# A change to a kernel

A Trainium2 kernel in Tile. Each change is traced through the code before it is run; then its result is given, and at the end why.

## The inputs

From the reference program:

~~~python
D_MODEL = 1024
BATCH = 1
SEQ = 1024
DEPTH = 1
MEM_LEN = 256
EXPAND = 2
D_MIX = EXPAND * D_MODEL
GLA_HEADS = 4
GLA_HEAD_K = 128
GLA_HEAD_V = 256
GLA_KEY_WIDTH = GLA_HEADS * GLA_HEAD_K
GLA_VAL_WIDTH = GLA_HEADS * GLA_HEAD_V
GLA_LOWRANK = 16
GLA_GATE_TAU = 16.0
HGRN_HEADS = 4
HGRN_HEAD_DIM = 128
HGRN_WIDTH = HGRN_HEADS * HGRN_HEAD_DIM
LB_FLOOR = 1e-30
XATTN_HEADS = 4
XATTN_HEAD_DIM = 128
XATTN_WIDTH = XATTN_HEADS * XATTN_HEAD_DIM
SPLIT_SIZES = (GLA_KEY_WIDTH, GLA_KEY_WIDTH, GLA_VAL_WIDTH, GLA_LOWRANK,
               HGRN_WIDTH, HGRN_WIDTH, HGRN_WIDTH,
               XATTN_WIDTH,
               D_MIX)
D_IN_PROJ = 6160
CHUNK = 16
NORM_EPS = 1e-6
kernel_name = "hybrid_gla_hgrn2_memxattn_parallel_heads"
_drawn_inputs = setup_inputs
def setup_inputs(seed: int = 0) -> dict:
    key = jax.random.key(seed)
    ks = jax.random.split(key, 14)
    f32 = jnp.float32
    nrm = lambda k, shape, scale: (jax.random.normal(k, shape, f32) * scale).astype(f32)
    return {
        "x": nrm(ks[0], (BATCH, SEQ, D_MODEL), 1.0),
        "mem": nrm(ks[1], (BATCH, MEM_LEN, D_MODEL), 1.0),
        "norm_w": 1.0 + nrm(ks[2], (DEPTH, D_MODEL), 0.1),
        "w_in": nrm(ks[3], (DEPTH, D_MODEL, D_IN_PROJ), D_MODEL ** -0.5),
        "gla_w_gate_up": nrm(ks[4], (DEPTH, GLA_LOWRANK, GLA_KEY_WIDTH), GLA_LOWRANK ** -0.5),
        "gla_b_gate": nrm(ks[5], (DEPTH, GLA_KEY_WIDTH), 0.1),
        "gla_norm_w": 1.0 + nrm(ks[6], (DEPTH, GLA_HEAD_V), 0.1),
        "hgrn_lower_bounds": nrm(ks[7], (DEPTH, HGRN_WIDTH), 0.5),
        "hgrn_norm_w": 1.0 + nrm(ks[8], (DEPTH, HGRN_HEAD_DIM), 0.1),
        "mem_norm_w": 1.0 + nrm(ks[9], (DEPTH, D_MODEL), 0.1),
        "w_mem_kv": nrm(ks[10], (DEPTH, D_MODEL, 2 * XATTN_WIDTH), D_MODEL ** -0.5),
        "xattn_norm_w": 1.0 + nrm(ks[11], (DEPTH, XATTN_HEAD_DIM), 0.1),
        "w_out": nrm(ks[12], (DEPTH, D_MIX, D_MODEL), D_MIX ** -0.5),
        "final_norm_w": 1.0 + nrm(ks[13], (D_MODEL,), 0.1),
    }
def setup_inputs(seed=0):
    import zlib
    import numpy as np
    out = dict(_drawn_inputs(seed))
    spreads = {}
    factors = {'gla_b_gate': 3.395}
    for name, (base, spread) in spreads.items():
        noise = np.random.default_rng([zlib.crc32(name.encode()), seed]).standard_normal(out[name].shape)
        drawn = base * np.exp(spread * noise) if base else spread * noise
        out[name] = __import__('jax').numpy.asarray(drawn.astype(out[name].dtype))
    for name, factor in factors.items():
        out[name] = (out[name] * factor).astype(out[name].dtype)
    return out
~~~

## The kernel

This version passes the check below. Parts that the changes do not touch are left out, as marked.

~~~python
from contextlib import ExitStack
import concourse.bass as bass
import concourse.tile as tile
from concourse import mybir
from concourse.masks import make_identity
F32 = mybir.dt.float32
F32R = mybir.dt.float32r
BF16 = mybir.dt.bfloat16
I32 = mybir.dt.int32
U32 = mybir.dt.uint32
U8 = mybir.dt.uint8
AF = mybir.ActivationFunctionType
ALU = mybir.AluOpType
AX = mybir.AxisListType
PSUM = bass.MemoryType.PSUM
P = 128
S = 1024
D = 1024
M = 256
KT = D // P
NB = S // P
HALF = S // 2
RANK = 16
EPS = 1e-6
AUX = 1536
QSCALE = 128 ** -0.5
LB_FLOOR = 1e-30
TAU = 16.0
WCOL = 1024
EARLY = 8
LO_ON_DVE = (0, 1, 4)
# ... lines 32 to 34 left out
DECAY_MIN_G = 2.0 ** -40
# ... lines 36 to 38 left out
GQ, GK, GV, GLR, HQ, HF, HI, XQ, GATE = 0, 512, 1024, 2048, 2064, 2576, 3088, 3600, 4112
V_NW, V_MNW, V_B, V_LB, V_GN, V_HN, V_XN = 0, 8, 16, 20, 24, 26, 27
# ... lines 41 to 43 left out
    kind, n = group
# ... lines 45 to 52 left out
    for kind, n in GROUPS:
# ... lines 54 to 71 left out
class Trunk:
    def __init__(self, tc, ctx, args, robust):
# ... lines 74 to 76 left out
        self.cp = ctx.enter_context(tc.tile_pool(name=tag + "c", bufs=1))
        self.sp = ctx.enter_context(tc.tile_pool(name=tag + "s", bufs=2))
        self.pp = ctx.enter_context(tc.tile_pool(name=tag + "pp", bufs=3, space=PSUM))
# ... lines 80 to 84 left out
        self.bg, self.tail = [], []
        self.sg_bufs = 2 if robust else 4
        self.o_bufs = 4 if robust else 5
    def t(self, tag, shape, dtype=F32, bufs=None):
        return self.sp.tile(shape, dtype, tag=tag, name=tag, **({"bufs": bufs} if bufs else {}))
    def c(self, name, shape, dtype=F32):
        return self.cp.tile(shape, dtype, tag=name, name=name)
    def ps(self, tag, shape):
        pool = self.pp if tag == "pp" else self.pa
        return pool.tile(shape, F32, tag=tag, name=tag)
# ... lines 95 to 110 left out
        hi = self.t("whi", [P, WCOL], F32R, bufs=3)
        lo = self.t("wlo", [P, WCOL], F32R, bufs=3)
        nc.scalar.copy(hi[:, :n], st[:, :n])
        eng = nc.vector if i in LO_ON_DVE else nc.gpsimd
# ... lines 115 to 140 left out
        hi, lo, n = self.ready.pop(i)
# ... lines 142 to 147 left out
    def split(self, to, x, eng):
        self.nc.scalar.copy(to[0], x)
        eng.tensor_tensor(to[1], x, to[0].bitcast(F32), op=ALU.subtract)
    def mm3(self, out, lhs, rhs, first, last):
        mm = self.nc.tensor.matmul
        mm(out, lhs[0], rhs[0], start=first, stop=False)
        mm(out, lhs[0], rhs[1], start=False, stop=False)
        mm(out, lhs[1], rhs[0], start=False, stop=last)
# ... lines 156 to 161 left out
        for _ in range(3):
# ... lines 163 to 178 left out
        nc.scalar.activation(out, tmp, AF.Exp, scale=-0.5)
# ... lines 180 to 183 left out
    def factors(self, sm, col, n):
        nc = self.nc
        acc = self.ps("pp", [P, HALF])
        for b in range(n):
            nc.tensor.matmul(acc[:, b : b + 1], sm[:, b * P : (b + 1) * P], self.ones[:, :1], start=True, stop=True)
        self.rsqrt_act(col[:, :n], acc[:, :n], col[:, 4 : 4 + n])
    def spread(self, ps, col, n):
        nc = self.nc
        diag = self.t("h", [P, HALF], bufs=2)
        for b in range(n):
            nc.vector.tensor_scalar(diag[:, b * P : (b + 1) * P], self.ident, col[:, b : b + 1], None, op0=ALU.mult)
        nc.tensor.matmul(ps, self.ones, diag[:, : n * P], start=True, stop=True)
    def warm(self, n):
        ps = self.ps("pp", [P, HALF])
        for _ in range(n):
# ... lines 199 to 201 left out
        self.ident = self.c("ident", [P, P])
        self.ones = self.c("ones", [P, P])
        self.glr = [self.c(f"glr{i}", [P, 96], F32R) for i in range(2)]
        self.vec = self.c("vec", [P, NVEC])
        self.small = self.c("small", [P, 16])
        self.eps = self.c("eps", [P, 1])
        self.tiny = {k: self.c("tiny" + k, [P, 64]) for k in "GH"}
        self.memT = [self.t("qk", [P, 4, M], bufs=4) for _ in range(2)]
# ... lines 210 to 277 left out
        gt = self.t("aux", [P, AUX], bufs=1)[:, :P]
# ... lines 279 to 291 left out
    def load_x(self, h, i):
        ks, sl = slice(4 * i, 4 * i + 4), slice(h * HALF, (h + 1) * HALF)
        self.nc.sync.dma_start(self.acc[:, ks, sl], self.a["xT"][:, ks, sl])
    def norm_x(self, h):
        nc = self.nc
        sl = slice(h * HALF, (h + 1) * HALF)
        sm = self.t("g", [P, HALF], bufs=2)
# ... lines 299 to 305 left out
        self.sm = sm
    def norm_x_factors(self):
        self.col = self.t("rs_r", [P, 8])
# ... lines 309 to 311 left out
        sl = slice(h * HALF, (h + 1) * HALF)
# ... lines 313 to 316 left out
        rb = self.ps("sc", [P, HALF])
# ... lines 318 to 328 left out
        mhi = [self.t("mh", [P, 2, M], F32R, bufs=4) for _ in range(4)]
        mlo = [self.t("ml", [P, 2, M], F32R, bufs=4) for _ in range(4)]
        hi = lambda k: mhi[k // 2][:, k % 2]
        lo = lambda k: mlo[k // 2][:, k % 2]
        sm = self.t("h", [P, M], bufs=2)
        rb = self.t("o", [P, M], bufs=self.o_bufs)
        col = self.c("col", [P, 8])
# ... lines 336 to 347 left out
        def scales():
            ps = self.ps("sc", [P, M])
            self.factors(sm, col, 2)
            self.spread(ps, col, 2)
            nc.scalar.copy(rb, ps)
        self.mk = self.t("v", [P, 8, M], bufs=1)
        self.mv = self.mk[:, 4:8].rearrange("p (a b) m -> p a (b m)", a=2)
        def key(i):
            def f():
                whi, wlo = self.w_next()
                if i % 2 == 0:
                    held.append(self.ps("tr" if i else "oT", [P, 2, M]))
                ps = held[i // 2][:, i % 2]
                for k in range(KT):
                    self.mm3(ps, (whi[:, k], wlo[:, k]), (hi(k), lo(k)), k == 0, k == KT - 1)
            return f
        accs, held = [], []
# ... lines 365 to 391 left out
        def part(h, q):
            def f():
                if h == 0 and q == 0:
                    st["w"] = self.w_next()
                if q == 0:
                    st["ps"] = self.ps("pp", [P, HALF])
                whi, wlo = st["w"]
                sl = slice(h * HALF, (h + 1) * HALF)
                for k in range(4 * q, 4 * q + 4):
                    w = (whi[k], wlo[k]) if isinstance(whi, list) else (whi[:, k], wlo[:, k])
                    self.mm3(
                        st["ps"], w, (self.hhi[:, k, sl], self.hlo[k // 2][:, k % 2, sl]), k == 0, k == KT - 1
                    )
                if q == 1:
                    evac(st["ps"], h)
            return f
# ... lines 408 to 416 left out
                ps = self.ps("pp", [P, HALF])
# ... lines 418 to 453 left out
        tr = self.ps("tr", [P, 512])
# ... lines 455 to 463 left out
                ps = self.ps("pp", [P, HALF])
# ... lines 465 to 492 left out
        sl = slice(h * HALF, (h + 1) * HALF)
        view = lambda x: x.rearrange("p (c h t) -> p c h t", h=2, t=64)
        gb, qb, kb = view(g["g"][s][h]), view(g["EQ"][s][:, sl]), view(g["EK"][s][:, sl])
        if h == 0:
            g.setdefault("T", {})[s] = self.t("T", [P, 2, NB], bufs=4)
        tt = g["T"][s][:, :, 4 * h : 4 * h + 4]
        tiny = self.tiny[g["kind"]]
# ... lines 500 to 522 left out
        kb = k.rearrange("p (c h t) -> p c h t", h=2, t=64)
        r = self.t("rng", [P, 4])
        nc.vector.tensor_reduce(r[:, 0:1], kb[:, :, 0], axis=AX.XY, op=ALU.max, apply_absolute_value=True)
        nc.vector.tensor_reduce(r[:, 1:2], g["T"][s], axis=AX.XY, op=ALU.min)
# ... lines 527 to 532 left out
        sc = [self.t(f"scr{s}", [P, 4, P], bufs=2) for _ in range(2)]
        tt = self.t("T", [P, 2, NB], bufs=4)
# ... lines 535 to 573 left out
                    ps = self.ps("sc", [P, 512])
# ... lines 575 to 594 left out
        first = []
# ... lines 596 to 628 left out
        first, second = [], []
# ... lines 630 to 670 left out
                    nc.vector.tensor_tensor(g["Q"][s][:, sl], ps, g["Q"][s][:, sl], op=ALU.mult)
# ... lines 672 to 687 left out
        cs = slice(c * P, (c + 1) * P)
        if g["kind"] == "X":
            g.setdefault("p", {})[c] = p = [self.t(n, [P, M], bufs=2) for n in ("kT", "S")]
            sc = self.ps("sc", [P, 2, M])
# ... lines 692 to 701 left out
                nc.tensor.matmul(sc[:, s], g["Q"][s][:, cs], self.mk[:, 2 * g["n"] + s], start=True, stop=True)
# ... lines 703 to 713 left out
            sc = self.ps("sc", [P, 2, P])
# ... lines 715 to 736 left out
            tr = self.ps("tr", [P, 2, P])
# ... lines 738 to 746 left out
    def step_T(self, g, c):
        if g["kind"] != "X":
            return
        nc = self.nc
        p = g["p"].pop(c)
        pT = [self.t("Y", [P, 2, P], bufs=2) for _ in range(2)]
        tr = self.ps("tr", [P, 2, 2, P])
        for s in range(2):
            for m in range(2):
                nc.tensor.transpose(tr[:, s, m], p[s][:, m * P : (m + 1) * P], self.ident)
        for s in range(2):
            nc.vector.tensor_copy(pT[s], tr[:, s])
        g.setdefault("pT", {})[c] = pT
    def by_parts(self, g):
        return g["kind"] == "G" and not self.robust
    def step_B(self, g, c):
        nc = self.nc
        cs = slice(c * P, (c + 1) * P)
        nh = 1 if g["kind"] == "G" else 2
# ... lines 766 to 773 left out
        else:
# ... lines 775 to 785 left out
                    nc.tensor.matmul(o[:, s], g["Q"][s][:, cs], g["S"][:, s], start=False, stop=True)
            if c < NB - 1:
                kT = g["kT"].pop(c)
                kv = self.ps("kv", [P, nh, w])
# ... lines 790 to 797 left out
                for s in range(nh):
                    T = g["T"][s]
                    T1, T2 = T[:, 0, c + 1 : c + 2], T[:, 1, c : c + 1]
# ... lines 801 to 810 left out
                        nc.vector.tensor_scalar(Y[:, s], g["S"][:, s], T2, None, op0=ALU.mult)
# ... lines 812 to 816 left out
        if c % 4 == 0:
            g["ss"] = self.t("ss", [P, 4, nh])
            g["o"] = {}
        osb = self.t("o", [P, nh, w], bufs=self.o_bufs)
        junk = self.t("junk", [P, 256], BF16, bufs=1)
        for s in range(nh):
            nc.scalar.activation(
                junk[:, s * w : (s + 1) * w], o[:, s], AF.Square, accum_out=g["ss"][:, c % 4, s : s + 1]
            )
        nc.vector.tensor_copy(osb, o)
# ... lines 827 to 832 stand in the diff
        w = 256 // nh
        n = 4 * nh
        os, ss, sums = g["o"], g["ss"], g["sum"][half] if g["kind"] == "X" else None
        sg = g["sg"]
        def norm():
            a = self.t("rs_a", [P, 8])
            r = self.t("rs_r", [P, 8])
            sv = ss.rearrange("p b h -> p (b h)")
            if g["kind"] == "X":
# ... lines 842 to 849 left out
            if g.get("last") and half:
# ... lines 851 to 854 left out
            if g["kind"] == "X":
                nc.vector.tensor_tensor(r, r, iv, op=ALU.mult)
# ... lines 857 to 863 stand in the diff
                for b in range(4):
                    ob = os[b].rearrange("p h w -> p (h w)")
                    nc.tensor.transpose(oT[:, b * P : (b + 1) * P], ob[:, e * P : (e + 1) * P], self.ident)
                col = {"G": V_GN + e, "H": V_HN, "X": V_XN}[g["kind"]]
                lo = self.t("ml", [P, HALF], F32R, bufs=4)
                hi = self.t("mh", [P, HALF], F32R, bufs=4)
                x = self.t("h", [P, HALF], bufs=2)
                nc.vector.scalar_tensor_tensor(
                    x, oT, self.vec[:, col : col + 1], sg[e, half], op0=ALU.mult, op1=ALU.mult
                )
                nc.scalar.copy(hi, x)
                eng = nc.vector if g.get("last") and half else nc.gpsimd
# ... lines 876 to 879 left out
    def gate_units(self, g):
        nc = self.nc
        g["sg"] = {}
        parts = []
        for e in range(2):
            def evac(ps, h, e=e):
                t = self.t("sg", [P, HALF], bufs=self.sg_bufs)
                nc.scalar.activation(t, ps, AF.Silu)
                g["sg"][e, h] = t
            parts.append(self.proj(evac))
        a, b = parts
        return a[:2] + b[:2], a[2:] + b[2:]
# ... lines 892 to 895 left out
            def f():
                if not st:
                    st[0], st[1] = self.w_next(), self.w_next()
                whi, wlo = st[h]
                ps = self.ps("pp", [P, HALF])[:, : c1 - c0]
                for e in range(2):
                    hi, lo = g["m"][e, b // 4]
                    sl = slice((b % 4) * P, (b % 4 + 1) * P)
                    self.mm3(ps, (hi[:, sl], lo[:, sl]), (whi[:, e, c0:c1], wlo[:, e, c0:c1]), e == 0, e == 1)
                dst = self.acc[:, b, h * HALF + c0 : h * HALF + c1]
                nc.vector.tensor_tensor(dst, dst, ps, op=ALU.add)
# ... lines 907 to 911 left out
        def square(b, i):
            def f():
                c0, c1 = cuts(b)[i : i + 2]
                if i == 0 and (b % 2 == 0 or b >= solo):
                    fin[b] = self.t("fss", [P, 2, 3])
                ss = fin[b][:, 0] if b in fin else fin[b - 1][:, 1]
                junk = self.t("sg", [P, HALF], bufs=self.sg_bufs)
                nc.scalar.activation(
                    junk[:, : c1 - c0], self.acc[:, b, c0:c1], AF.Square, accum_out=ss[:, i : i + 1]
                )
            return f
# ... lines 923 to 957 left out
    def run(self):
# ... lines 959 to 961 left out
        mem = self.memory()
# ... lines 963 to 970 left out
        def second_half():
            self.norm_x_apply(1)
            for i in range(2):
                nc.sync.dma_start(self.acc[:, 4 * i : 4 * i + 4], self.a["x"][:, 4 * i : 4 * i + 4])
# ... lines 975 to 1045 left out
        last = self.out_units(groups[-1], True)
# ... lines 1047 to 1052 left out
    def verdict(self):
# ... lines 1054 to 1056 left out
        ps = self.ps("pp", [P, HALF])
        nc.tensor.matmul(ps[:1, :NFLAG], self.ones[:, :1], self.gd, start=True, stop=True)
        nc.vector.tensor_reduce(cnt[:, 0:1], ps[:1, :NFLAG], axis=AX.X, op=ALU.add)
# ... lines 1060 to 1062 left out
LAYOUT = PLAN + [("v", GV, 256, 0, 4), ("v", GV, 256, 4, 4), ("glr",)]
SCRATCH = 512
NSLOT = 5
# ... lines 1066 to 1071 stand in the diff
        self.dp = ctx.enter_context(tc.tile_pool(name="fd", bufs=1, space=DRAM))
        self.ops, self.loads, self.raws = [], [], {}
        self.n_prep = self.n_load = self.live = 0
        self.slots = {}
    def load(self, entry, j):
        self.loads.append((entry, j))
        return len(self.loads) - 1
# ... lines 1079 to 1090 stand in the diff
            self.issue(self.n_load)
    def prepare(self, i):
        nc = self.nc
        raw, need, sub, free, make = self.ops[i]
        while self.n_load <= need:
            self.issue(self.n_load)
        if sub:
            d, a, b = (self.raws[j] for j in sub)
            nc.vector.tensor_tensor(d, a, b, op=ALU.subtract)
        if make:
            self.slots[i] = make(self.raws[raw])
        else:
            hi = self.t("whi", [P, HALF], F32R, bufs=NSLOT)
# ... lines 1104 to 1111 stand in the diff
        self.n_prep = i + 1
        self.live += 1
    def w(self, i, k):
        while self.n_prep <= i:
# ... lines 1116 to 1123 stand in the diff
        self.live -= 1
    def a_tile(self, dtype=F32R):
# ... lines 1126 to 1133 stand in the diff
        self.ones = self.c("ones", [P, P])
        self.vec = self.c("vec", [P, NVEC])
        self.small = self.c("small", [P, 16])
# ... lines 1137 to 1161 stand in the diff
        self.gcol = 0
        self.scm = [self.c(f"scm{i}", [P, 2, P]) for i in range(2)]
        mf = self.t("h", [P, P], bufs=2)
        nc.vector.memset(mf, 1.0)
        nc.gpsimd.affine_select(
            mf, mf, pattern=[[1, P]], compare_op=ALU.is_ge, fill=0.0, base=0, channel_multiplier=-1
# ... lines 1168 to 1183 left out
    def norm_x(self, h):
        nc = self.nc
        sm = self.t("acc", [P, HALF], bufs=3)
        for k in range(KT):
            if k == 0:
                nc.scalar.square(sm, self.x[h][0])
            else:
                sq = self.t("sg", [P, HALF], bufs=self.sg_bufs)
                nc.scalar.square(sq, self.x[h][k])
                nc.vector.tensor_tensor(sm, sm, sq, op=ALU.add)
        self.sm = sm
    def halves(self, name, x, eng):
# ... lines 1196 to 1255 stand in the diff
        def key(i):
            def f():
# ... lines 1258 to 1292 stand in the diff
        mm(out, lhs[0], rhs[1], start=False, stop=False, skip_group_check=skip)
        mm(out, lhs[1], rhs[0], start=False, stop=last, skip_group_check=skip)
    def pair(self, c1, c2, ev):
        nc, add = self.nc, self.add
        b11, b12 = self.load(("in", c1), 0), self.load(("in", c2), 0)
        b22, b21 = self.load(("in", c2), 1), self.load(("in", c1), 1)
        base = add(b11)
        add(b11, b12, (b11, b12, b11))
# ... lines 1301 to 1325 left out
        def part(p, q):
            def f():
                if p == 0 and q == 0:
                    st["ps"] = [self.ps("pp", [P, HALF]) for _ in range(3)]
                if q == 0:
                    st["w"] = self.w(base + p, 4)
                whi, wlo = st["w"]
                name, bank = prods[p]
                for k in (2 * q, 2 * q + 1):
                    self.mm3(
                        st["ps"][bank],
                        (whi[:, k], wlo[:, k]),
                        self.A[name][k],
# ... lines 1339 to 1341 left out
                    )
                if q == 1:
                    self.w_done(base + p)
# ... lines 1345 to 1350 stand in the diff
        c, d = (self.load(("v", col, 256, 4, 4), j) for j in range(2))
        base = add(a)
        add(b)
# ... lines 1354 to 1358 left out
        def part(p, j):
            def f():
                if p == 0 and j == 0:
                    g["v"] = self.t("v", [P, NB, 256], bufs=1)
                    st["ps"] = [self.ps(t, [P, 2, 256]) for t in ("o", "kv", "sc", "tr")]
                whi, wlo = self.w(base + p, 2)
                name = ("A11" if j < 2 else "S1") if p < 2 else "A12" if p < 4 else "A22"
                for i in range(2):
                    sl = slice((2 * j + i) % 4 * P, ((2 * j + i) % 4 + 1) * P)
                    for k in range(2):
                        hi, lo = self.A[name][2 * (p % 2) + k]
                        first, last = p == 0 and i == k == 0, (p == 3 or p == 5) and i == k == 1
# ... lines 1371 to 1396 left out
        base = self.add(r, make=pack(0))
        self.add(r, make=pack(1))
        self.add(r, free=(r,), make=pack(2))
# ... lines 1400 to 1403 left out
                ps = self.ps("pp", [P, HALF])
# ... lines 1405 to 1431 left out
    def gates_gla(self, g, n):
        nc = self.nc
        def part(h):
            def f():
# ... lines 1436 to 1444 left out
                ps = self.ps("pp", [P, HALF])
                sl = slice(h * HALF, (h + 1) * HALF)
                nc.tensor.matmul(ps, self.wup[:, n * P : (n + 1) * P], self.glrT[:, sl], start=True, stop=True)
                bias = self.vec[:, V_B + n : V_B + n + 1]
                gt = g["EQ"][0][:, sl]
                a = self.t("h", [P, HALF], bufs=2)
                nc.scalar.activation(a, ps, AF.Abs, bias=bias)
                nc.scalar.activation(gt, ps, AF.Relu, bias=self.nbias[:, n : n + 1], scale=-1.0)
                with self.tc.issue_after(g["set"]):
# ... lines 1454 to 1463 stand in the diff
        qb, kb = view(g["EQ"][s][:, h * HALF : (h + 1) * HALF]), view(ek)
        if s not in g.setdefault("T", {}):
            g["T"][s] = self.t("T", [P, 2, NB], bufs=4)
        tt = g["T"][s][:, :, 4 * h : 4 * h + 4]
        tiny = self.tiny[g["kind"]]
        def scans():
            nc.vector.memset(kb[:, :, 0, 63:64], 1.0)
            for c in range(4):
                nc.vector.tensor_tensor_scan(qb[:, c, 1], qb[:, c, 1], tiny, 1.0, op0=ALU.mult, op1=ALU.max)
                nc.vector.tensor_tensor_scan(
                    kb[:, c, 0, 0:63][:, ::-1],
                    qb[:, c, 0, 1:64][:, ::-1],
                    tiny[:, :63],
                    1.0,
                    op0=ALU.mult,
                    op1=ALU.max,
                )
            nc.vector.tensor_tensor(tt[:, 0], kb[:, :, 0, 0], qb[:, :, 0, 0], op=ALU.mult)
            nc.vector.tensor_copy(tt[:, 1], qb[:, :, 1, 63])
        return [
            scans,
            lambda: nc.vector.reciprocal(qb[:, :, 0], kb[:, :, 0]),
            lambda: nc.vector.reciprocal(kb[:, :, 1], qb[:, :, 1]),
        ]
    def plus(self, out, ps, u):
        self.nc.vector.tensor_tensor(out, ps, u, op=ALU.add)
    def summed(self, ps, u):
        if u is None:
            return ps
# ... lines 1493 to 1499 stand in the diff
            for i in range(2):
                if g["Q"][i] is None:
                    g["Q"][i] = self.t("qk", [P, S], bufs=4)
            out = g["Q"][e][:, h * HALF : (h + 1) * HALF]
            if u is None:
# ... lines 1505 to 1511 stand in the diff
        c = GATE + P * etiles((g["kind"], g["n"]))
        def ev(e, h, ps, u):
            t = g["sg"][e, h] = self.t("sg", [P, HALF], bufs=self.sg_bufs)
            if u is not None:
                self.plus(t, ps, u)
            nc.scalar.activation(t, ps if u is None else t, AF.Silu)
        return self.pair(c, c + P, ev)
    def qk_units(self, g, n):
        nc = self.nc
        done = []
        def ev(e, h, ps, u):
            t = (g["Q"], g["K"])[e][0][:, h * HALF : (h + 1) * HALF]
            nc.vector.tensor_tensor(t, self.summed(ps, u), t, op=ALU.mult)
            done.append(e)
            if e == 1 and done.count(1) == 2:
                self.check_range(g, 0, g["K"][0])
        return self.pair(GQ + P * n, GK + P * n, ev)
    def hq_units(self, g, n):
        nc = self.nc
        def ev(e, h, ps, u):
            t = g["Q"][e][:, h * HALF : (h + 1) * HALF]
            nc.vector.tensor_tensor(t, self.summed(ps, u), t, op=ALU.mult)
        return self.pair(HQ + P * 2 * n, HQ + P * (2 * n + 1), ev)
    def hf_units(self, g, n):
# ... lines 1536 to 1538 left out
        def ev(s, h, ps, u):
# ... lines 1540 to 1545 left out
            col = 2 * n + s
            lm, lr = self.lb_max[:, col : col + 1], self.lb_rest[:, col : col + 1]
            sl = slice(h * HALF, (h + 1) * HALF)
            gt, k, ek = g["EQ"][s][:, sl], g["K"][s][:, sl], g["EK"][:, (j % 2) * HALF : (j % 2 + 1) * HALF]
# ... lines 1550 to 1558 left out
            self.bg += self.decays(g, s, h, ek) + [keys]
        return self.pair(HF + P * 2 * n, HF + P * (2 * n + 1), ev)
    def split_q(self, g, c):
        if not hasattr(self, "qs"):
            t = self.t("wup", [P, HALF], F32R, bufs=1).rearrange("p (i s t) -> p i s t", i=2, s=2)
            self.qs = t[:, 0], t[:, 1]
# ... lines 1565 to 1570 stand in the diff
        nc = self.nc
        e0 = etiles((g["kind"], g["n"]))
        base = len(self.ops)
        for h in range(2):
            for j in range(2):
                r = self.load(("out", e0, h), j)
                self.add(r, free=(r,))
# ... lines 1578 to 1588 left out
        def unit(n, c0=0, c1=HALF):
            h, b = order[n]
            def f():
# ... lines 1592 to 1594 left out
                ps = self.ps("pp", [P, HALF])[:, : c1 - c0]
                for e in range(2):
                    hi, lo = g["m"][e, b // 4]
# ... lines 1598 to 1614 left out
        def square(b, i):
            def f():
                c0, c1 = cuts(b)[i : i + 2]
                if i == 0 and (b % 2 == 0 or b >= solo):
                    fin[b] = self.t("fss", [P, 2, 3])
                ss = fin[b][:, 0] if b in fin else fin[b - 1][:, 1]
                junk = self.t("sg", [P, HALF], bufs=self.sg_bufs)
                h = c0 // HALF
                x = acc[h, b][:, c0 - h * HALF : c1 - h * HALF]
                nc.scalar.activation(junk[:, : c1 - c0], x, AF.Square, accum_out=ss[:, i : i + 1])
            return f
# ... lines 1626 to 1661 left out
    def loop(self, g, fill):
# ... lines 1663 to 1670 left out
        for c in range(NB):
# ... lines 1672 to 1678 left out
            if pend and c > 3:
                pend.pop(0)()
            self.background()
        self.tail = self.step_C(g, 1)
    def run(self):
# ... lines 1684 to 1703 stand in the diff
            if i >= 1:
                if i >= 2:
                    n, kind = g["n"], g["kind"]
                    if kind == "G":
                        u = self.glr_units() if n == 0 else []
                        u += self.gates_gla(g, n) + self.v_units(g, GV + 256 * n)
                        u += self.gate_units(g) + self.qk_units(g, n)
                    else:
                        u = self.hf_units(g, n) + self.v_units(g, HI + 256 * n)
                        u += self.gate_units(g) + self.hq_units(g, n)
                    first.append(u)
# ... lines 1715 to 1733 stand in the diff
                self.background()
            self.loop(g, fill[i])
        for i, f in enumerate(last):
            f()
            if self.tail and (i == 0 or i >= 6):
                self.tail.pop(0)()
        assert self.gcol == NFLAG and self.n_prep == len(self.ops), (self.gcol, self.n_prep, len(self.ops))
# ... lines 1741 to 1812 left out
~~~

## The check

Each version is built for the chip and then run in the instruction-level simulator with its race detector on. The run must end, and the outputs must be finite and agree with the reference within bounds. A version can fail by a data race, a semaphore race, a deadlock, NaN or inf, wrong values, a read of memory that it has not written, or a refusal by the build. The simulator fills memory that was never written with NaN and refuses most reads of bytes that still belong to an earlier tile. Tile gives a tile its slot at its first write; tiles of one tag take their slots in the order in which the code first writes them, while other ready work may be reordered; a deadlock over slots is found when the kernel is built. The race detector takes semaphore waits and drains, with what follows from them, as order. Queue order serves between TensorE's matmuls and transposes, except in the row-tile case below; on another engine it does not order a compute instruction's write after an earlier compute instruction's read, whatever the distance. It also counts as data races, when nothing orders them, two engines on one PSUM bank and 32-partition quadrant, reads included; two matmuls from different row tiles of one tiling mode into one bank and quadrant; and two Pool instructions in which different Q7 cores both read or both write the same 16 partitions, the cores being counted from each operand's start partition. A wait on an engine's compute instruction covers its earlier compute instructions. Most reads of SBUF or PSUM bytes last written under another tensor's name are refused, padding included.

## Change 1, to the kernel above

~~~diff
--- before.py
+++ after.py
@@ -827,6 +827,8 @@
         g["o"][c % 4] = osb
     def eps_of(self, g):
         return EPS
+    def scale_o(self, x, r):
+        self.nc.vector.tensor_scalar(x, x, r, None, op0=ALU.mult)
     def step_C(self, g, half):
         nc = self.nc
         nh = 1 if g["kind"] == "G" else 2
@@ -857,7 +859,7 @@
             for b in range(4):
                 for s in range(nh):
                     i = b * nh + s
-                    nc.vector.tensor_scalar(os[b][:, s], os[b][:, s], r[:, i : i + 1], None, op0=ALU.mult)
+                    self.scale_o(os[b][:, s], r[:, i : i + 1])
         def gate(e):
             def f():
                 oT = self.ps("oT", [P, HALF])
@@ -1066,6 +1068,7 @@
 NRAW = 5
 LOOKAHEAD = 2
 DRAM = bass.MemoryType.DRAM
+CAP_G = TAU * 40 * 0.6931471805599453
 class Fast(Trunk):
     def __init__(self, tc, ctx, args):
         super().__init__(tc, ctx, args, False)
@@ -1079,12 +1082,12 @@
     def add(self, raw, need=None, sub=None, free=(), make=None):
         self.ops.append((raw, raw if need is None else need, sub, free, make))
         return len(self.ops) - 1
-    def issue(self, i, tag="wst", bufs=NRAW):
-        entry, j = self.loads[i]
+    def fetch_w(self, t, entry, j):
         n = P if entry[0] == "glr" else HALF
-        t = self.t(tag, [P, HALF], bufs=bufs) if tag == "wst" else self.a_tile(F32)
         self.nc.sync.dma_start(t[:, :n], self.a["w"][LAYOUT.index(entry), :, j * HALF : j * HALF + n])
-        self.raws[i] = t
+        return t
+    def issue(self, i):
+        self.raws[i] = self.fetch_w(self.t("wst", [P, HALF], bufs=NRAW), *self.loads[i])
         self.n_load = i + 1
     def prefetch(self):
         while self.n_load < len(self.loads) and len(self.raws) < NRAW:
@@ -1104,8 +1107,7 @@
             lo = self.t("wlo", [P, HALF], F32R, bufs=NSLOT)
             x = self.raws[raw]
             nc.scalar.copy(hi, x)
-            eng = nc.vector if i in self.on_dve else nc.gpsimd
-            eng.tensor_tensor(lo, x, hi.bitcast(F32), op=ALU.subtract)
+            nc.vector.tensor_tensor(lo, x, hi.bitcast(F32), op=ALU.subtract)
             self.slots[i] = (hi, lo)
         for j in free:
             del self.raws[j]
@@ -1116,8 +1118,7 @@
             self.prepare(self.n_prep)
         while self.n_prep < min(i + 1 + LOOKAHEAD, len(self.ops)) and self.live < NSLOT:
             self.prepare(self.n_prep)
-        if self.n_prep > 16:
-            self.prefetch()
+        self.prefetch()
         return [t.rearrange("p (k n) -> p k n", k=k) for t in self.slots[i]]
     def w_done(self, i):
         del self.slots[i]
@@ -1126,8 +1127,7 @@
         return self.cp.tile([P, HALF], dtype, tag="A", name="A", bufs=56)
     def load_x(self, h, ks):
         for k in ks:
-            t = self.x[h][k] = self.a_tile(F32)
-            self.nc.sync.dma_start(t, self.a["xT"][:, k, h * HALF : (h + 1) * HALF])
+            self.nc.sync.dma_start(self.x[h][k], self.a["xT"][:, k, h * HALF : (h + 1) * HALF])
     def setup(self):
         nc = self.nc
         self.ident = self.c("ident", [P, P])
@@ -1137,25 +1137,29 @@
         self.eps = self.c("eps", [P, 1])
         self.tiny = {k: self.c("tiny" + k, [P, 64]) for k in "GH"}
         self.memT = [self.t("qk", [P, 4, M], bufs=4) for _ in range(2)]
-        self.x = [[None] * KT for _ in range(2)]
         nc.scalar.dma_start(self.vec, self.a["vec"])
         self.act_set("natural_log_exp_and_others")
-        early = lambda a, b: [self.issue(i, "A") for i in range(a, b)]
-        for i in range(4):
-            nc.sync.dma_start(self.memT[i // 2][:, 2 * (i % 2) : 2 * (i % 2) + 2], self.a["memT"][:, 2 * i : 2 * i + 2])
-            if i == 0:
-                early(0, 2)
-        early(2, 8)
-        self.load_x(0, range(4))
-        early(8, 10)
-        self.load_x(0, range(4, 8))
-        early(10, 16)
-        self.load_x(1, range(8))
+        self.mw = {(name, i, j): self.a_tile(F32) for name in ("mk", "mv") for i in range(4) for j in range(2)}
+        self.x = [[self.a_tile(F32) for _ in range(KT)] for _ in range(2)]
+        def mem_w(name, *idx):
+            for i in idx:
+                for j in range(2):
+                    self.fetch_w(self.mw[name, i, j], (name, i), j)
+        def mem_t(*idx):
+            for i in idx:
+                nc.sync.dma_start(
+                    self.memT[i // 2][:, 2 * (i % 2) : 2 * (i % 2) + 2], self.a["memT"][:, 2 * i : 2 * i + 2]
+                )
+        mem_t(0)
+        mem_w("mk", 0)
+        mem_t(1, 2, 3)
+        mem_w("mk", 1, 2, 3)
+        self.mw_mv = mem_w
         make_identity(nc, self.ident)
         nc.vector.memset(self.ones, 1.0)
         self.warm(12)
         nc.vector.memset(self.eps, EPS)
-        nc.vector.memset(self.tiny["G"], DECAY_MIN_G)
+        nc.vector.memset(self.tiny["G"], CAP_G)
         nc.vector.memset(self.tiny["H"], DECAY_MIN)
         self.mask = self.c("mask", [P, P], U32)
         self.gd = self.c("gd", [P, NFLAG])
@@ -1196,60 +1200,69 @@
         hi, lo = self.a_tile(), self.a_tile()
         self.split((hi, lo), x, eng)
         self.A.setdefault(name, []).append((hi, lo))
-    def norm_x_apply(self, h):
+    def norm_scale(self, h, ks):
+        nc = self.nc
+        for k in ks:
+            t = self.x[h][k]
+            nc.vector.scalar_tensor_tensor(
+                t, t, self.vec[:, V_NW + k : V_NW + k + 1], self.rb, op0=ALU.mult, op1=ALU.mult
+            )
+    def norm_spread(self):
+        self.rb = self.ps("sc", [P, HALF])
+        self.spread(self.rb, self.col, 4)
+    def first_half(self):
+        nc = self.nc
+        self.A = {}
+        self.norm_spread()
+        self.norm_scale(0, range(4, 8))
+        for k in range(4, 8):
+            self.halves("A12", self.x[0][k], nc.gpsimd)
+        self.norm_scale(0, range(4))
+        for k in range(4):
+            self.halves("A11", self.x[0][k], nc.vector)
+    def second_half(self):
         nc = self.nc
         x, y = self.x
-        rb = self.ps("sc", [P, HALF])
-        self.spread(rb, self.col, 4)
-        def scale(k):
-            t = self.x[h][k]
-            nc.vector.scalar_tensor_tensor(t, t, self.vec[:, V_NW + k : V_NW + k + 1], rb, op0=ALU.mult, op1=ALU.mult)
-        if h == 0:
-            self.A = {}
-            for k in range(KT):
-                scale(k)
-                self.halves("A11" if k < 4 else "A12", x[k], nc.vector if k % 2 else nc.gpsimd)
-            return
+        self.norm_spread()
+        self.norm_scale(1, range(4, 8))
+        self.norm_scale(1, range(4))
         for k in range(4):
-            scale(k)
-            scale(k + 4)
             t = self.t("h", [P, HALF], bufs=2)
-            nc.vector.tensor_tensor(t, x[k], y[k], op=ALU.subtract)
-            nc.vector.tensor_tensor(y[k], y[k], y[k + 4], op=ALU.add)
-            self.halves("S1", y[k], nc.gpsimd)
-            self.halves("A22", y[k + 4], nc.gpsimd)
-            nc.vector.tensor_tensor(y[k], y[k], x[k], op=ALU.subtract)
-            self.halves("S2", y[k], nc.vector)
-            self.halves("S3", t, nc.gpsimd)
-            t = self.t("h", [P, HALF], bufs=2)
-            nc.vector.tensor_tensor(t, x[k + 4], y[k], op=ALU.subtract)
-            self.halves("S4", t, nc.vector)
+            nc.vector.tensor_tensor(t, y[k], y[k + 4], op=ALU.add)
+            self.halves("S1", t, nc.vector)
+            self.halves("A22", y[k + 4], nc.vector if k % 2 else nc.gpsimd)
+            nc.vector.tensor_tensor(y[k + 4], t, x[k], op=ALU.subtract)
+    def more_sums(self):
+        nc = self.nc
+        x, y = self.x
+        s4 = {}
+        for k in range(4):
+            self.halves("S2", y[k + 4], nc.vector)
+            s4[k] = self.t("h", [P, HALF], bufs=2) if k == 3 else y[k + 4]
+            nc.vector.tensor_tensor(s4[k], x[k + 4], y[k + 4], op=ALU.subtract)
+            nc.vector.tensor_tensor(y[k], x[k], y[k], op=ALU.subtract)
+        for k in range(4):
+            self.halves("S3", y[k], nc.vector)
+        for k in range(4):
+            self.halves("S4", s4[k], nc.vector)
     def memory(self):
         nc = self.nc
-        mhi = [self.t("mh", [P, 2, M], F32R, bufs=4) for _ in range(4)]
-        mlo = [self.t("ml", [P, 2, M], F32R, bufs=4) for _ in range(4)]
-        hi = lambda k: mhi[k // 2][:, k % 2]
-        lo = lambda k: mlo[k // 2][:, k % 2]
+        mm = nc.tensor.matmul
+        scaled = [self.t("mh", [P, 2, M], bufs=4) for _ in range(4)]
+        x_ = lambda k: self.memT[k // 4][:, k % 4]
+        xs = lambda k: scaled[k // 2][:, k % 2]
         sm = self.t("acc", [P, M], bufs=3)
         rb = self.t("o", [P, M], bufs=self.o_bufs)
         col = self.c("col", [P, 8])
         for k in range(KT):
-            x, w = self.memT[k // 4][:, k % 4], self.vec[:, V_MNW + k : V_MNW + k + 1]
-            nc.scalar.activation(hi(k), x, AF.Copy, scale=w)
-            nc.vector.scalar_tensor_tensor(lo(k), x, w, hi(k).bitcast(F32), op0=ALU.mult, op1=ALU.subtract)
+            nc.vector.tensor_scalar(xs(k), x_(k), self.vec[:, V_MNW + k : V_MNW + k + 1], None, op0=ALU.mult)
         for k in range(KT):
-            x = self.memT[k // 4][:, k % 4]
             if k == 0:
-                nc.scalar.square(sm, x)
+                nc.scalar.square(sm, x_(k))
             else:
                 sq = self.t("h", [P, M], bufs=2)
-                nc.scalar.square(sq, x)
+                nc.scalar.square(sq, x_(k))
                 nc.vector.tensor_tensor(sm, sm, sq, op=ALU.add)
-        def scales():
-            ps = self.ps("sc", [P, M])
-            self.factors(sm, col, 2)
-            self.spread(ps, col, 2)
-            nc.scalar.activation(rb, ps, AF.Copy, scale=QSCALE)
         self.mk = self.t("v", [P, 2, 4, M], F32R, bufs=1)
         self.mv = self.t("aux", [P, 2, HALF], bufs=1)
         accs, held = [], []
@@ -1258,35 +1271,34 @@
                 if i % 2 == 0:
                     held.append(self.ps("tr" if i else "oT", [P, 2, M]))
                 ps = held[i // 2][:, i % 2]
-                for j in range(2):
-                    whi, wlo = self.w(2 * i + j, 4)
-                    for k in range(4):
-                        kk = 4 * j + k
-                        self.mm3(ps, (whi[:, k], wlo[:, k]), (hi(kk), lo(kk)), kk == 0, kk == KT - 1)
-                    self.w_done(2 * i + j)
+                for k in range(KT):
+                    w = self.mw["mk", i, k // 4][:, (k % 4) * P : (k % 4 + 1) * P]
+                    mm(ps, w, xs(k), start=k == 0, stop=k == KT - 1)
             return f
         def val(i):
             def f():
                 if not accs:
                     accs.extend([self.ps(t, [P, HALF]) for t in ("o", "kv")])
-                for kk in range(2):
-                    k = 2 * i + kk
-                    w = [t[:, 0] for t in self.w(8 + k, 1)]
+                for j in range(2):
+                    k = 2 * i + j
                     for b in range(2):
-                        sl = slice(b * P, (b + 1) * P)
-                        self.mm3(accs[b], (hi(k)[:, sl], lo(k)[:, sl]), w, k == 0, k == KT - 1)
-                    self.w_done(8 + k)
-                if i == 0:
-                    scales()
-                    for j in range(4):
-                        t = self.t("h", [P, M], bufs=2)
-                        nc.vector.tensor_tensor(t, held[j // 2][:, j % 2], rb, op=ALU.mult)
-                        self.split((self.mk[:, 0, j], self.mk[:, 1, j]), t, nc.vector)
+                        mm(accs[b], xs(k)[:, b * P : (b + 1) * P], self.mw["mv", i, j], start=k == 0, stop=k == KT - 1)
                 if i == 3:
                     for b in range(2):
                         nc.scalar.activation(self.mv[:, b], accs[b], AF.Copy, scale=col[:, b : b + 1])
             return f
-        return [key(i) for i in range(4)] + [val(i) for i in range(4)]
+        def scales():
+            ps = self.ps("sc", [P, M])
+            self.factors(sm, col, 2)
+            self.spread(ps, col, 2)
+            nc.scalar.activation(rb, ps, AF.Copy, scale=QSCALE)
+        def finish(j):
+            def f():
+                t = self.t("h", [P, M], bufs=2)
+                nc.vector.tensor_tensor(t, held[j // 2][:, j % 2], rb, op=ALU.mult)
+                self.split((self.mk[:, 0, j], self.mk[:, 1, j]), t, nc.vector)
+            return f
+        return [key(i) for i in range(4)], [val(i) for i in range(4)], scales, [finish(j) for j in range(4)]
     def mm3(self, out, lhs, rhs, first, last, skip=False):
         mm = self.nc.tensor.matmul
         mm(out, lhs[0], rhs[0], start=first, stop=False, skip_group_check=skip)
@@ -1345,6 +1357,34 @@
                     after(p)
             return f
         return [part(p, q) for p in range(7) for q in range(2)]
+    def pair_direct(self, c1, c2, ev):
+        nc, add = self.nc, self.add
+        b11, b21, b12, b22 = (self.load(("in", c), j) for c in (c1, c2) for j in range(2))
+        base = add(b21)
+        add(b22)
+        add(b11)
+        add(b12)
+        add(b21, None, (b21, b21, b11), (b11, b21))
+        add(b22, None, (b22, b22, b12), (b12, b22))
+        ps = {}
+        def part(n, q):
+            h, e = n // 4, n % 2
+            i = (0, 1, 2, 3, 2, 3, 4, 5)[n]
+            name = ("A12", "A11", "S1", "A22")[n // 2]
+            first, last = n % 4 < 2, n % 4 > 1
+            def f():
+                if first and q == 0:
+                    ps[e] = self.ps("pp", [P, HALF])
+                whi, wlo = self.w(base + i, 4)
+                for k in (2 * q, 2 * q + 1):
+                    self.mm3(ps[e], (whi[:, k], wlo[:, k]), self.A[name][k], first and k == 0, last and k == 3)
+                if q == 1:
+                    if n not in (2, 3):
+                        self.w_done(base + i)
+                    if last:
+                        ev(e, h, ps[e], None)
+            return f
+        return [part(n, q) for n in range(8) for q in range(2)]
     def v_units(self, g, col):
         nc, add = self.nc, self.add
         a, b = (self.load(("v", col, 256, 0, 4), j) for j in range(2))
@@ -1454,10 +1494,43 @@
                     nc.scalar.activation(a, a, AF.Exp, scale=-1.0)
                 nc.scalar.activation(a, a, AF.Ln, bias=1.0)
                 nc.vector.tensor_tensor(gt, gt, a, op=ALU.add)
-                nc.scalar.activation(gt, gt, AF.Exp, scale=-1.0 / TAU)
-                self.bg += self.decays(g, 0, h, g["EK"][0][:, sl])
+                self.bg += self.decays_gla(g, h)
             return f
         return [part(0), part(1)]
+    def decays_gla(self, g, h):
+        nc = self.nc
+        sl = slice(h * HALF, (h + 1) * HALF)
+        qb, kb = (g[n][0][:, sl].rearrange("p (c h t) -> p c h t", h=2, t=64) for n in ("EQ", "EK"))
+        if h == 0:
+            g["T"] = {0: self.t("T", [P, 2, NB], bufs=4)}
+            g["TT"] = self.t("TT", [P, NB])
+        tt = g["T"][0][:, :, 4 * h : 4 * h + 4]
+        cap = self.tiny["G"]
+        def scans():
+            nc.vector.memset(kb[:, :, 0, 63:64], 0.0)
+            for c in range(4):
+                nc.vector.tensor_tensor_scan(kb[:, c, 1], qb[:, c, 1], cap, 0.0, op0=ALU.add, op1=ALU.min)
+                nc.vector.tensor_tensor_scan(
+                    kb[:, c, 0, 0:63][:, ::-1],
+                    qb[:, c, 0, 1:64][:, ::-1],
+                    cap[:, :63],
+                    0.0,
+                    op0=ALU.add,
+                    op1=ALU.min,
+                )
+            nc.vector.tensor_tensor(tt[:, 0], kb[:, :, 0, 0], qb[:, :, 0, 0], op=ALU.add)
+            nc.vector.tensor_copy(tt[:, 1], kb[:, :, 1, 63])
+        def exps():
+            r = 1.0 / TAU
+            nc.scalar.activation(tt, tt, AF.Exp, scale=-r)
+            nc.scalar.activation(qb[:, :, 0], kb[:, :, 0], AF.Exp, scale=r)
+            nc.scalar.activation(qb[:, :, 1], kb[:, :, 1], AF.Exp, scale=-r)
+            nc.scalar.activation(kb[:, :, 0], kb[:, :, 0], AF.Exp, scale=-r)
+            nc.scalar.activation(kb[:, :, 1], kb[:, :, 1], AF.Exp, scale=r)
+            if h == 1:
+                T = g["T"][0]
+                nc.vector.tensor_tensor(g["TT"][:, : NB - 1], T[:, 0, 1:], T[:, 1, : NB - 1], op=ALU.mult)
+        return [scans, exps]
     def decays(self, g, s, h, ek):
         nc = self.nc
         view = lambda x: x.rearrange("p (c h t) -> p c h t", h=2, t=64)
@@ -1493,7 +1566,7 @@
         t = self.t("h", [P, HALF], bufs=2)
         self.plus(t, ps, u)
         return t
-    def xq_units(self, g, n):
+    def xq_units(self, g, n, pair=None):
         nc = self.nc
         g["Q"] = [None, None]
         def ev(e, h, ps, u):
@@ -1505,7 +1578,7 @@
                 nc.scalar.copy(out, ps)
             else:
                 self.plus(out, ps, u)
-        return self.pair(XQ + P * 2 * n, XQ + P * (2 * n + 1), ev)
+        return (pair or self.pair)(XQ + P * 2 * n, XQ + P * (2 * n + 1), ev)
     def gate_units(self, g):
         nc = self.nc
         g["sg"] = {}
@@ -1565,6 +1638,82 @@
             self.mk_hi = self.mk[:, 0]
             self.mk_lo = [self.mk[:, 1, 0:2], self.mk[:, 1, 2:4]]
         super().split_q(g, c)
+    def step_T(self, g, c):
+        if g["kind"] != "X":
+            return
+        nc = self.nc
+        p = g["p"].pop(c)
+        pT = [self.t("Y", [P, 2, P], bufs=2) for _ in range(2)]
+        tr = self.ps("tr", [P, 2, 2, P])
+        for s in range(2):
+            for m in range(2):
+                nc.tensor.transpose(tr[:, s, m], p[s][:, m * P : (m + 1) * P], self.ident)
+        for s in range(2):
+            nc.scalar.copy(pT[s], tr[:, s])
+        g.setdefault("pT", {})[c] = pT
+    def step_B(self, g, c):
+        nc = self.nc
+        cs = slice(c * P, (c + 1) * P)
+        kind = g["kind"]
+        nh = 1 if kind == "G" else 2
+        w = 256 // nh
+        o = self.ps("o", [P, nh, w])
+        if kind == "X":
+            pT = g["pT"].pop(c)
+            for s in range(2):
+                hs = slice((2 * g["n"] + s) * P, (2 * g["n"] + s + 1) * P)
+                for m in range(2):
+                    nc.tensor.matmul(o[:, s], pT[s][:, m], self.mv[:, m, hs], start=m == 0, stop=m == 1)
+        else:
+            scm = g["scm"].pop(c)
+            v = g["v"][:, c].rearrange("p (h w) -> p h w", h=nh)
+            if kind == "G":
+                if c == 0:
+                    self.split(g["vs"], v[:, 0], nc.vector)
+                self.mm3(o[:, 0], g["scs"][c % 2], g["vs"], True, c == 0)
+                if c > 0:
+                    self.mm3(o[:, 0], g["Qs"][c % 2], g["Ss"], False, True)
+            else:
+                for s in range(nh):
+                    nc.tensor.matmul(o[:, s], scm[s], v[:, s], start=True, stop=c == 0)
+                    if c > 0:
+                        nc.tensor.matmul(o[:, s], g["Q"][s][:, cs], g["S"][:, s], start=False, stop=True)
+            if c < NB - 1:
+                kT = g["kT"].pop(c)
+                kv = self.ps("kv", [P, nh, w])
+                if kind == "G":
+                    self.mm3(kv[:, 0], (kT[:, 0], kT[:, 1]), g["vs"], True, True)
+                    self.split(g["vs"], g["v"][:, c + 1], nc.vector)
+                else:
+                    for s in range(nh):
+                        nc.tensor.matmul(kv[:, s], kT[:, s], v[:, s], start=True, stop=True)
+                Y = kv
+                if c > 0:
+                    Y = self.t("Y", [P, nh, w], bufs=2)
+                    nc.vector.tensor_tensor(Y, kv, g["S"], op=ALU.add)
+                Sn = self.t("S", [P, nh, w], bufs=2)
+                if kind == "G":
+                    nc.scalar.activation(Sn, Y, AF.Copy, scale=g["TT"][:, c : c + 1])
+                    self.split(g["Ss"], Sn[:, 0], nc.vector)
+                else:
+                    for s in range(nh):
+                        T = g["T"][s]
+                        T1, T2 = T[:, 0, c + 1 : c + 2], T[:, 1, c : c + 1]
+                        nc.vector.tensor_scalar(Sn[:, s], Y[:, s], T2, T1, op0=ALU.mult, op1=ALU.mult)
+                g["S"] = Sn
+        if c % 4 == 0:
+            g["ss"] = self.t("ss", [P, 4, nh])
+            g["o"] = {}
+        osb = self.t("o", [P, nh, w], bufs=self.o_bufs)
+        nc.scalar.copy(osb, o)
+        junk = self.t("junk", [P, 256], BF16, bufs=1)
+        for s in range(nh):
+            nc.scalar.activation(
+                junk[:, s * w : (s + 1) * w], osb[:, s], AF.Square, accum_out=g["ss"][:, c % 4, s : s + 1]
+            )
+        g["o"][c % 4] = osb
+    def scale_o(self, x, r):
+        self.nc.scalar.activation(x, x, AF.Copy, scale=r)
     def eps_of(self, g):
         return EPS / QSCALE**2 if g["kind"] == "G" else EPS
     def out_units(self, g, last):
@@ -1684,20 +1833,12 @@
         nc = self.nc
         self.scm_i = 0
         self.sums = {}
-        self.on_dve = {0, 2, 4, 6, 8, 10, 12, 14}
         groups = [{"kind": kind, "n": n} for kind, n in GROUPS]
         groups[-1]["last"] = True
-        for i in range(4):
-            for j in range(2):
-                r = self.load(("mk", i), j)
-                self.add(r, free=(r,))
-        for i in range(4):
-            for j in range(2):
-                r = self.load(("mv", i), j)
-                self.add(r, free=(r,))
         first, fill = [], []
         x0, x1 = groups[:2]
-        first.append(self.xq_units(x0, 0) + self.gate_units(x0))
+        q0 = self.xq_units(x0, 0, self.pair_direct)
+        first.append(self.gate_units(x0))
         fill.append(self.xq_units(x1, 1) + self.gate_units(x1))
         first.append([])
         for i, g in enumerate(groups):
@@ -1715,19 +1856,31 @@
                 fill.append(self.out_units(groups[i - 1], False))
         last = self.out_units(groups[-1], True)
         self.setup()
-        mem = self.memory()
-        for f in mem[:3]:
+        key, val, scales, finish = self.memory()
+        self.load_x(0, range(8))
+        self.mw_mv("mv", 0, 1)
+        self.load_x(1, range(8))
+        self.mw_mv("mv", 2, 3)
+        self.prefetch()
+        for f in key:
             f()
         self.norm_x(0)
-        mem[3]()
+        val[0]()
         self.norm_x_factors()
-        self.norm_x_apply(0)
-        for f in mem[4:7]:
-            f()
+        val[1]()
+        self.first_half()
+        val[2]()
         self.norm_x(1)
         self.norm_x_factors()
-        mem[7]()
-        self.norm_x_apply(1)
+        val[3]()
+        self.second_half()
+        for n, f in enumerate(q0):
+            f()
+            if n == 7:
+                scales()
+                self.more_sums()
+        for f in finish:
+            f()
         for i, g in enumerate(groups):
             self.emit(first[i])
             while self.bg or self.tail:
~~~

### Trace

1. Hunks in the diff's order.
 - `scale_o` is added and `step_C` calls it. Fast overrides it with a ScalarE Copy that has a per-partition scale.
 - `CAP_G` is added. `fetch_w` and `issue` are split, with tag `wst` and 5 bufs.
 - `prepare` always subtracts on VectorE. `w` always prefetches.
 - `load_x` fills preallocated `A` tiles. `setup` makes 16 `mw` and 16 `x` tiles in tag `A` (56 bufs).
 - `norm_x_apply` becomes `norm_scale`, `norm_spread`, `first_half`, `second_half` and `more_sums`.
 - `memory` uses fp32 matmuls straight from `mw`, and returns `key`, `val`, `scales` and `finish` separately.
 - `pair_direct` is new. `gates_gla` goes to log space through `decays_gla`.
 - `xq_units` takes a pair function. `step_T` and `step_B` are overridden. `run` has a new order.

2. Does `fetch_w` bring the layout the matmuls expect? For `mk`, `self.mw["mk", i, k // 4][:, (k % 4) * P : (k % 4 + 1) * P]` takes block k%4 of 128 columns, as the removed `self.w(2 * i + j, 4)` with `whi[:, k]` did. For `mv`, k = 2i+j takes all 512 columns, as `self.w(8 + k, 1)` did. Eight `mk` and eight `mv` tiles are filled: `mem_w("mk", 0)`, then 1, 2, 3, and `self.mw_mv("mv", 0, 1)` and `(2, 3)` in `run`. Every one is written before its reader, so this is settled.

3. Can tag `A` run out? Up to `more_sums` there are 32 fp32 tiles plus 7 names × 4 × 2 = 56 halves, over 56 slots.
 - After `first_half`: 32 + 16 = 48.
 - `second_half` adds 16. By then the keys and vals that read the 16 `mw` tiles have been issued, so 16 x + 32 halves = 48.
 - `S2`, k=0: 34 + 16 = 50; x tiles fall away in pairs after that.
 - `S3` starts at 40 halves, y0..y3 and y4..y6, which is 47, and peaks below 56.
 - `S4`: k=0 makes 50 + 3 = 53, k=1 makes 52 + 2 = 54, k=2 makes 54 + 1 = 55, and k=3 makes 56 + 0 because `s4[3]` lies in `h`.
 The total fits exactly, and the `if k == 3` is what makes it fit.

4. Is the algebra of `pair_direct` right, and do the slots turn? The loads are b11, b21, b12, b22 = 0..3. Ops 0..5 are b21, b22, b11, b12, b21−b11, b22−b12.
 - n=0: A12·b21; n=2: A11·b11. The sum is the first half.
 - n=4: S1·b11; n=6: A22·(b21−b11). With S1 = A21+A22 this equals A21·b11 + A22·b21.
 - Live slots: w(0) prepares 0..2 (3 live), and n=0 drops one. w(1) adds op 3 (3 live). w(2) adds op 4 (3) and w(3) adds op 5 (4). Ops 2 and 3 end at n=4 and n=5. w(4) adds op 6.
 The count never passes NSLOT=5. `q0` is built before `gate_units(x0)`, so op numbers 0..5 are the ones `base` assumes.

5. Raw tiles: `run` prefetches loads 0..4. Op 4 frees 0 and 1, op 5 frees 2 and 3, and `prefetch` then refills up to `NRAW`. At most 5 are held here.

6. PSUM in `run`: `held` uses `oT` and `tr`, `accs` uses `o` and `kv`, `rb` uses `sc`. In `q0` two `pp` tiles are open for h=0. The enumerated n == 7 is part(3, 1), where `ev` has consumed the second one. `scales` then takes one `pp` through `factors` and one `sc` through `ps`. `finish` reads `held` before any group loop takes `tr` or `oT`. No slot cycle appears.

7. `scales` writes `col` and `rb`. Who reads them, and when?
 - Writer: `self.factors(sm, col, 2)`, whose `self.rsqrt_act(col[:, :n], acc[:, :n], col[:, 4 : 4 + n])` fills columns 0..1, with 4..5 as scratch.
 - Reader of `rb`: `finish`, called after the `q0` loop, hence after `scales`. That is in order.
 - Reader of `col`: inside `val(3)`, the kept lines `if i == 3:` and `nc.scalar.activation(self.mv[:, b], accs[b], AF.Copy, scale=col[:, b : b + 1])`.
 Before the change, `val(0)` called `scales()` itself under `if i == 0:`, so `col` was written three calls before `val(3)`. That block is removed.

8. The new `run` by hand: `key` 0..3; `norm_x(0)`; `val[0]()`; `norm_x_factors`; `val[1]()`; `first_half`; `val[2]()`; `norm_x(1)`; `norm_x_factors`; `val[3]()`; `second_half`; then `q0`, where `if n == 7:` calls `scales()`. So `val[3]()` issues the two ScalarE reads of `col[:, 0:1]` and `col[:, 1:2]` before `factors` is traced at all.

9. Could something else write those bytes first? `col = self.c("col", [P, 8])` is a local of `memory`, in the bufs=1 pool under its own tag. `norm_x_factors` works on another tile, `self.col = self.t("rs_r", [P, 8])`. Nothing in `memory` between the allocation and the closures touches `col`, and no memset of it is printed. Could the scheduler move the write ahead? Dependencies are recorded in program order, so the later write becomes a write after the read and cannot feed it. The read therefore meets a tile with no writer.

10. What follows: the tile gets its slot only at its first write, and the read comes earlier. Either it is caught as a read of unwritten memory, or the simulator's NaN fill goes into `self.mv` as the scale. The first thing wrong is the read itself, and NaN in the attention output is only its consequence.

11. `decays_gla`: the scans add and clamp at `CAP_G` ≈ 443.6, so exp(443.6/16) ≈ 2^40 is finite. `kb[:, :, 0, 63:64]` is memset to 0, the scan fills 0..62, and the other scan fills `kb[:, c, 1]` before `tt[:, 1]` copies its column 63. `TT` columns 0..6 are written at h=1, and `step_B` reads c < 7. This is complete.

12. `step_B`: for kind `G`, `Sn` is an SBUF output of a ScalarE Copy from PSUM or SBUF with a [P,1] scale, which the Trainium skill's ScalarE page allows as a pointer operand. `osb` is copied before the squares read it. The `vs` re-split follows its matmuls in trace order, so dependency tracking orders it.

13. Weighing: slots, algebra, layouts and the log-space gates hold up on the printed lines. One fault is certain on every schedule: `val[3]()` uses `col` as its scale before `scales()` has written it. The forecast is failure by a read of memory never written. NaN downstream is the alternative label, and a refusal by the build is less likely.

Verdict before the run: it reads memory that it has not written, or goes out of bounds (chance of passing: 4 in 100).

### Result

The version read memory that it had not written, or went out of bounds.

~~~text
RuntimeError: Attempt to read data for sbuf tensor col_170 (id: 59) accessed memory that's uninitialized
~~~

## Trying a fix

Steps 7 to 9 found it. The message's `col_170` (id 59) is `memory`'s tile `col`, read as scale by `val[3]()` while `scales()` waits for `n == 7`. Its inputs `sm` and `ones` are ready earlier, so the call belongs before `val[3]()`, also ahead of `finish`, the reader of `rb`.

~~~diff
--- before.py
+++ after.py
@@ -1873,4 +1873,5 @@
         self.norm_x(1)
         self.norm_x_factors()
+        scales()
         val[3]()
         self.second_half()
@@ -1878,5 +1879,4 @@
             f()
             if n == 7:
-                scales()
                 self.more_sums()
         for f in finish:
~~~

`factors` now writes columns 0 and 1 before both ScalarE reads, and `rb` is still ready for `finish`. Besides the slots of `col` and of `rb` (tag `o`, held until `finish`), `scales` takes `pp`, `sc` and one `h` slot, none of these held open across it: `first_half` has finished with its `sc` tile and `second_half` takes the next later. No tag `A` tile moves, so the exact count of 56 stands. The remaining risk is a second fault that the early stop hid, in `pair_direct` or the log-space decays. Chance of passing: 87 in 100.

The patched version passed the check.

The run confirms the order: with `scales()` traced before `val[3]()`, no unwritten read is left and the rest of the change passes; the patched version was not run on a chip. The patch cures the fault. It gives up the change's late place for `scales()` inside the `q0` loop. Moving the two `mv` copies behind `scales()` instead would keep that place, with `accs` held longer; no run tested it.

## Why change 1 failed

The rule is the check's: a version can fail by a read of memory that it has not written. In the passing kernel `val(0)` itself called `scales()` under `if i == 0:`, so the write always came before the read in `val(3)`. The message names the tile and not the reading instruction. In the printed code only `val(3)` reads that tile before `scales()` writes it, and the patch that moves that one call ahead of `val[3]()` passed.

A chip would be harmed (not run): by the code, `mv` would be scaled by whatever those bytes held, not by the factors.

The trace in hindsight. The forecast was right. Steps 7 and 8 decided it by listing the writer and readers of `col` and walking the new order in `run`. The recounts hold: 48, 50, 47 and 53 to 56 slots in tag `A`, 3 and 4 live weight slots, list position 7 as part(3, 1), and 2^40 for the cap.

Step 8's "before `factors` is traced at all" rests on left-out lines. `norm_x_factors` must fill `self.col` before `norm_spread` reads it, probably through `factors`; what is shown is that `factors` on `memory`'s `col` comes later. Step 9's account of `norm_x_factors` rests on left-out lines beyond the tile it takes.

The result settles step 10's alternative: the read was refused before any NaN was reported. The patched version shows that the slots, algebra and gates pass the check.

To carry over. When a call that fills a tile is taken out of one closure and scheduled separately, list every reader of each tile it writes, not only the obvious one. Then check the new call order against the earliest reader: here `rb` was still in time and `col` was not.
